# A change to a kernel

A Trainium2 kernel in raw Bass. Each change is traced through the code before it is run; then its result is given, and at the end why.

## The inputs

From the reference program:

~~~python
D_MODEL = 1024
BATCH = 1
SEQ = 1024
DEPTH = 2
GRID_W = 64
CTX_LEN = 256
EPS = 1e-6
NEG = -1e30
Q_BLOCK = 128
ROPE_DIM = 64
ROPE_THETA = 10000.0
A_HEADS = 8
A_KV_HEADS = 2
A_HEAD_DIM = ROPE_DIM
A_WINDOW = 128
B_HEADS = 4
B_HEAD_DIM = ROPE_DIM
C_HEADS = 4
C_Q_RANK = 256
C_KV_RANK = 128
C_NOPE_DIM = 128
C_ROPE_DIM = ROPE_DIM
C_V_DIM = 128
D_HEADS = 8
D_HEAD_DIM = 64
D_WIN_ROWS = 8
D_WIN_COLS = 16
MIX_EVEN = A_HEADS * A_HEAD_DIM + B_HEADS * 2 * B_HEAD_DIM
MIX_ODD = C_HEADS * C_V_DIM + D_HEADS * D_HEAD_DIM
EVEN_SPLITS = (A_HEADS * A_HEAD_DIM, A_KV_HEADS * A_HEAD_DIM, A_KV_HEADS * A_HEAD_DIM, B_HEADS * 2 * B_HEAD_DIM, B_HEADS * 2 * B_HEAD_DIM, B_HEADS * 2 * B_HEAD_DIM, MIX_EVEN)
ODD_SPLITS = (C_Q_RANK, C_KV_RANK, C_ROPE_DIM, D_HEADS * D_HEAD_DIM, D_HEADS * D_HEAD_DIM, D_HEADS * D_HEAD_DIM, MIX_ODD)
IN_EVEN = sum(EVEN_SPLITS)
IN_ODD = sum(ODD_SPLITS)
DEPTH_2 = 1
PLE_DIM = 256
HEAD_DIM = 64
ATTN_WIDTH = D_MODEL // 2
SSM_GROUP = 16
def setup_inputs(seed=0):
    out = dict(first_inputs(seed))
    for name, value in second_inputs(seed + 1).items():
        if name != "x":
            out[name + "_2"] = value
    return out
def setup_inputs(seed=0):
    import zlib
    import numpy as np
    out = dict(_drawn_inputs(seed))
    spreads = {}
    factors = {'ev_norm_g': 8.0,
     'ev_b_ada': 3.395,
     'ev_a_sink': 8.0,
     'ev_b_lambda': 8.0,
     'ev_b_subln_g': 8.0,
     'od_norm_g': 8.0,
     'od_b_ada': 4.978,
     'od_c_q_norm_g': 8.0,
     'od_c_kv_norm_g': 8.0,
     'od_d_rpb': 8.0,
     'final_norm_g': 3.056,
     'mix_norm_2': 8.0,
     'q_norm_2': 8.0,
     'k_norm_2': 8.0,
     'lambda_re_2': 64.0,
     'lambda_im_2': 55.016,
     'log_dt_2': 57.976,
     'b_re_2': 64.0,
     'b_im_2': 64.0,
     'c_re_2': 64.0,
     'c_im_2': 64.0,
     'b_glu_2': 40.836,
     'ple_norm_2': 64.0,
     'p_2': 2.893,
     'w_ple_gate_2': 4.329,
     'w_ple_proj_2': 2.895}
    for name, (base, spread) in spreads.items():
        noise = np.random.default_rng([zlib.crc32(name.encode()), seed]).standard_normal(out[name].shape)
        drawn = base * np.exp(spread * noise) if base else spread * noise
        out[name] = jnp.asarray(drawn.astype(out[name].dtype))
    for name, factor in factors.items():
        out[name] = (out[name] * factor).astype(out[name].dtype)
    return out
~~~

## The kernel

This version passes the check below. Parts that the changes do not touch are left out, as marked.

~~~python
import math
from contextlib import ExitStack
import numpy as np
import concourse.bass as bass
from concourse import mybir
F32 = mybir.dt.float32
ACT = mybir.ActivationFunctionType
ALU = mybir.AluOpType
AX_X = mybir.AxisListType.X
P = 128
D = 1024
KC = D // P
S = 1024
# ... lines 14 to 43 left out
    mult = dilated_multiplicity(delta)
# ... lines 45 to 87 left out
def build(nc, io, out):
    x, ctx_in = io["x"][0], io["ctx"][0]
    ctx = ExitStack()
    with ctx:
        def sb(name, n, dt=F32):
            return ctx.enter_context(nc.sbuf_tensor(name, [P, n], dt))
        def sem(name):
            return ctx.enter_context(nc.semaphore(name))
        dram = lambda name, shape: nc.dram_tensor(name, shape, F32, kind="Internal").ap()
        x_mid = dram("x_mid", [S + L, D])
        x_out = dram("x_out", [S, D])
        x_mix = dram("x_mix", [S, D])
        y_window = dram("y_window", [P, 4, S + L])
        inverse_window = dram("inverse_window", [8, S + L])
        y_even = dram("y_even", [S + L, D])
        y_grid = dram("y_grid", [P, 4, S])
        inverse_grid = dram("inverse_grid", [8, S])
# ... lines 105 to 111 stand in the diff
        end_weights = dram("end_weights", [P, 4096])
        out_weights = dram("out_weights", [2, P, 2304])
        rotations = dram("rotations", [P, 4096])
        toeplitz = dram("toeplitz", [16, 32, P])
        rpb_table = dram("rpb_table", [8, 8, 31, 24])
        hT = sb("hT", KC * (S + L))
        RQ = sb("RQ", 16384)
        RW = sb("RW", 2 * 4096)
        RP = sb("RP", 7168)
        RX = sb("RX", 3 * 1024)
# ... lines 122 to 131 left out
        hT3 = hT[:, :].rearrange("p (k t) -> p k t", k=KC)
# ... lines 133 to 207 left out
        s_bglu = sem("glu_bias_loaded")
        s_wglu = sem("glu_weights_loaded")
# ... lines 210 to 216 stand in the diff
        s_yglu = sem("ssm_output_ready")
        s_yssm = sem("ssm_output_stored")
# ... lines 219 to 222 left out
        s_pw = sem("embedding_weights_loaded")
# ... lines 224 to 264 left out
        def new_weights(src, k, ncols, slot=None):
            if slot is None:
                slot = (len(slot_weights[0]) + len(slot_weights[1])) % 2
            before = slot_weights[slot][-1] if slot_weights[slot] else None
            weights.append({"src": src, "k": k, "c": ncols, "last": None, "slot": slot, "loads": 1,
                            "before": before, "nth": len(slot_weights[slot])})
            slot_weights[slot].append(len(weights) - 1)
            return len(weights) - 1
        def kview(ap):
            return ap.rearrange("(k p) c -> p k c", p=P)
        def w_buf(n):
            w = weights[n]
            o, home = (w["slot"] % 2 * 4096, RW) if w["slot"] < 2 else ((w["slot"] - 2) * 4096, RQ)
            return home[:, o:o + w["k"] * w["c"]].rearrange("p (k c) -> p k c", k=w["k"])
        def wait_weights(eng, n):
            eng.wait_ge(s_w[weights[n]["slot"]], 16 * weights[n]["loads"] * (weights[n]["nth"] + 1))
# ... lines 281 to 284 left out
        def plan_ada_chunk(a):
            j = len(a["w"]) + (0 if a["part"] == "cols" else 4)
            step = {"n": None, "fill": None, "turned": []}
            if len(a["w"]) < a["chunks"]:
                first = a["layer"] == 0 and a["part"] == "cols"
                n = new_weights(kview(a["w_ada"][:, j * 512:(j + 1) * 512]), KC, 512, slot=2 + j if first else None)
# ... lines 291 to 305 left out
        def plan_groups(tiles, gain, modulated, by_columns=False):
# ... lines 307 to 309 left out
                g = {"tiles": tiles[at:at + n], "first": xn_count[0] + at, "after": None, "gain": gain, "mod": modulated,
                     "j": 1 if tiles[at] >= NT else 0, "by_columns": by_columns, "fills": [None] * KC, "planned": 0, "side": None}
# ... lines 312 to 336 left out
        def plan_proj(src, k, ncols, kind, tiles, dst, side="dve", turns=0, lhs=None, gain=None, y=None, turned_by=None,
                      back=False, hooks=None, jobs={}, needs={}, w=None, beside=None, beside_at={}, ahead=None, ahead_at=None,
                      absorb_at={}):
# ... lines 340 to 364 left out
                r["tiles"].append(j)
# ... lines 366 to 382 left out
        def new_columns(w, pieces):
            seven_slabs[0] += 1
            return {"n": None, "w": w, "pieces": pieces, "ready": 4 * seven_slabs[0]}
# ... lines 386 to 423 left out
        def plan_seven(kind, src, tiles, dst, plain, pieces, sums_at, first_at, y=None, gain=None, back=False, turned_by=None, ahead=(),
                       ahead_sums=None, in_classes=False):
# ... lines 426 to 445 left out
                r["tiles"].append(j)
# ... lines 447 to 462 left out
                r["tiles"] += [a, b]
            if kind == "gate":
                y_free[first:] = [(s_stage, j["st"] + 1) for j in r["tiles"]]
# ... lines 466 to 468 left out
        def plan_across(src, dst, columns, sums_at, first_at, y, inverse, context, back, ahead=()):
# ... lines 470 to 652 left out
                r["tiles"].append({"t": t, "m": [None, None], "x": new_x(), "xn": xn_count[0] + i, "rq": None, "rq2": None, "at": i,
                                   "turned": None})
            def turn_later(i):
                r["tiles"][i]["turned"] = turn.new("act")
# ... lines 657 to 663 left out
                pair = {"at": p, "tiles": r["tiles"][2 * p:2 * p + 2], "quads": [None, None]}
                r["pairs_out"].append(pair)
                for name in ("rq", "rq2") if kind == "final" else ("rq",):
                    for j in pair["tiles"]:
# ... lines 668 to 673 left out
                        for i, j in enumerate(pair["tiles"]):
# ... lines 675 to 708 left out
            r["tiles"] = [{"t": t, "m": main.new("dve"), "hook": None, "jobs": jobs.get(t, []), "now": now.get(t, []),
                           "needs": {4: gs[1], 8: gs[2]}.get(t)} for t in tiles]
            for j in r["tiles"]:
# ... lines 712 to 714 left out
                    r["tiles"][i]["f"] = turn.new("act")
                    r["tiles"][i]["st"] = new_stage(r["tiles"][i]["f"])
# ... lines 717 to 735 left out
            return local + [{"at": at, "k0": S, "w": L, "add": None}], tiles
# ... lines 737 to 764 left out
        at = lambda home, *cs: [home[:, c:c + 1024] for c in cs]
        columns = [at(RQ, 10240, 11264, 12288, 13312), at(RQ, 14336, 15360) + at(RX, 0, 1024)]
# ... lines 767 to 819 left out
        columns = [[RQ[:, 9216 + 1024 * i:10240 + 1024 * i] for i in range(4)],
                   [RQ[:, 13312 + 1024 * i:14336 + 1024 * i] for i in range(3)] + [RP[:, 6144:7168]]]
        stages.append(plan_crossed([kview(wo[:, 448:960]), kview(wo[:, 960:1472])], [qdT, kdT], columns,
                                   [RP[:, c:c + 2048] for c in (0, 2048, 4096, 0)], RS[:, 768:1024]))
        stages.append(plan_seven("copy", kview(wo[:, 1472:1984]), with_ctx, vd, 2,
                                 [RP[:, 4096 + 1024 * i:5120 + 1024 * i] for i in range(3)], RP[:, 0:4096], RS[:, 768:1024]))
# ... lines 826 to 844 left out
        at = lambda home, *cs: [home[:, c:c + 1024] for c in cs]
        columns = [at(RX, 0, 1024) + at(RQ, 12288, 13312), at(RQ, 14336, 8192, 9216, 11264)]
        stages.append(plan_seven("gate", kview(wo[:, 1984:2496]), tokens, yT2[:, 0:4, :], 2, at(RQ, 8192, 9216, 11264),
                                 *gate_homes, (y_odd, 0), back=True))
        stages.append(plan_across(kview(wo[:, 2496:3008]), yT2[:, 4:8, :], columns, *gate_homes, y_grid, inverse_grid, False, True))
        out_pieces = [[RQ[:, c:c + 1024] for c in cs] for cs in ((8192, 9216, 11264), (12288, 13312, 14336))]
        out_groups = [((2, 1, 0), 0, 2), ((2, 1, 1), 0, 2), ((2, 1, 2), 0, 2), ((3, 0, 2), 0, 2)]
        stages.append(plan_out_pairs(io["od_w_out"][0], tokens, yT2, x_mid, x_out, "final", 2, False, out_groups,
# ... lines 853 to 860 left out
        stages += [prep,
                   plan_proj(kview(w2[:, 1024:1536]), KC, 512, "copy", tokens[:4], vl, side="act",
                             jobs=turns_mix, needs={0: gs[0]}),
                   plan_proj(kview(w2[:, 2048:2560]), KC, 512, "ssm_in", tokens, u_ssm, side="act", lhs="h8",
                             hooks={1: "c", 2: "end", 5: "toeplitz"}, needs={0: gs[1]}),
                   ]
        stages[-2]["tiles"][2]["turned_behind"] = (1, 3, 5, 7)
        stages[-2]["tiles"][3]["turned_behind"] = (0, 2, 4, 6)
        mask_dilated = RM[:, 0:832]
        far_values = [[RX[:, 512 * i:512 * i + 512] for i in range(4)],
                      [RX[:, 2048:2560], RX[:, 2560:3072], RP[:, 3072:3584], RP[:, 3584:4096]]]
# ... lines 872 to 878 left out
                pieces = [{"at": 0, "k0": P * key_tiles[0], "w": w, "far": far, "add": mask_dilated[:, end - w:end]}]
# ... lines 880 to 884 left out
        stages += [plan_seven(kind, kview(w2[:, c:c + 512]), ts, dst_j, 0, homes[j % 2], RP[:, 0:4096], YR[:, 0:256],
# ... lines 886 to 894 left out
        ssm = {"kind": "ssm", "gates": [], "attention": [], "send": [], "quads": []}
        gate_w = [new_weights(kview(w2[:, c:c + 512]), KC, 512) for c in (2560, 1536)]
        def plan_gate():
            n = len(ssm["gates"])
# ... lines 899 to 906 stand in the diff
            view = home.rearrange("p (i k t) -> p i k t", i=4, k=4)
            gate_rows.append(new_rows(None, *block, [view[:, i] for i in range(4)]))
            gate_rows[-1]["n"] = gate_w[1]
        def plan_gate_quad(g, b):
            q = new_quad(token_columns[g], gate_rows[1 - b])
            weights[gate_w[1]]["last"] = q["p3"]
            q["halves"] = []
            for j in (1, 0):
                n = len(ssm["gates"])
                e = {"n": n, "w": gate_w[1], "a": n - 8, "b": 2 * b + j, "tok": slice(512 * g, 512 * g + 512)}
                ssm["attention"].append(e)
                ssm["gates"].append(e)
                q["halves"].append(e)
            ssm["quads"].append(q)
# ... lines 921 to 936 left out
        ssm["columns"], ssm["rows"] = token_columns, gate_rows
# ... lines 938 to 940 left out
        gated_columns = RQ[:, 4096:8192].rearrange("p (k t) -> p k t", k=4)
        def product_of(i):
            return gated_columns[:, :, P * i:P * i + P], product_turned(i)
# ... lines 944 to 946 left out
        mix_pieces = [[hT3[:, 4 * j:4 * j + 4, 512 + 256 * i:768 + 256 * i] for i in range(3)] for j in range(2)]
        mix_groups = [((2, 0, 2), 0, 2), ((2, 1, 0), 0, 2), ((2, 1, 2), 0, 2), ((3, 0, 0), 0, 2)]
        stages.append(plan_out_pairs(io["w_out_2"][0], tokens, None, x_out, x_mix, "plain", 3, False, mix_groups,
                                     mix_pieces, last_sums_at))
        gs = stages[-1]["groups"]
        out_mix = stages[-1]
        ple = {"kind": "ple", "w": [], "tiles": [], "pairs_ple": [], "slabs": [], "order": []}
        for j in range(2):
            n = new_weights(kview(io["w_ple_gate_2"][0][:, 512 * j:512 * j + 512]), KC, 512)
# ... lines 956 to 958 left out
        ple["tiles"] = [{"t": t, "x": new_x(), "fg": [None, None], "fp": [None, None], "jobs": [[], []]} for t in tokens]
        for p in range(4):
            pair = {"at": p, "tiles": ple["tiles"][2 * p:2 * p + 2], "quads": [None, None]}
            ple["pairs_ple"].append(pair)
            if p:
                pair["rows"] = new_rows(hT3, 2 * p, 2 * p + 1, last_sums_at(p))
            for c in range(2):
                if p == 0:
                    for i, j in enumerate(pair["tiles"]):
# ... lines 968 to 972 left out
                else:
                    pair["quads"][c] = new_quad(ple["slabs"][c], pair["rows"])
                    for i in (1, 0):
                        pair["tiles"][i]["fp"][c] = main.new("dve")
# ... lines 977 to 981 left out
        for i, st in enumerate(stages):
# ... lines 983 to 985 left out
        def xn_slot(i):
            return RP[:, (i % 7) * 1024:(i % 7 + 1) * 1024]
# ... lines 988 to 990 left out
            if i < out_even["tiles"][0]["x"]:
# ... lines 992 to 1027 left out
        w_proj = RQ[:, 10240:12288].rearrange("p (k c) -> p k c", k=2)
# ... lines 1029 to 1035 left out
                    for j in s["tiles"]:
# ... lines 1037 to 1050 left out
        last_norm = all_stages[1]["tiles"][-1]["xn"]
        row_m = RM[:, 0:1024]
        bank_o = psum[:, 7, :]
        def pair_turned(c):
            return RP[:, 5120 + c % 4 * 512:5632 + c % 4 * 512]
        def turned_diff(u, ch):
            if ch["home"]:
                return RS[:, 512 + 256 * (u["at"] % 2):768 + 256 * (u["at"] % 2)]
            return RP[:, 5120 + 1024 * (u["at"] % 2):6144 + 1024 * (u["at"] % 2)]
# ... lines 1060 to 1062 left out
        def turned_half(ch, half):
            at = 5120 + ch["c"] % 4 * 512
            v = RP[:, at:at + P * len(ch["tiles"])].rearrange("p (i q) -> p i q", q=P)
# ... lines 1066 to 1083 left out
        def normed_out(g, k, src):
            t0, n = g["tiles"][0] * P, len(g["tiles"]) * P
            if not g["by_columns"] or t0 >= S:
                return hT3[:, k, t0:t0 + n], src
            o = hT3[:, k, 0:S].rearrange("p (b r c) -> p r b c", b=8, r=16)[:, t0 // 64:(t0 + n) // 64]
# ... lines 1089 to 1094 left out
        end_turned = RP[:, 0:4096].rearrange("p (r j n) -> p r j n", r=16, j=2)
        ca = [v.rearrange("p (r t c) -> p r t c", r=16, t=9) for v in (RQ[:, 8192:10496], RP[:, 4096:6400])]
# ... lines 1097 to 1099 left out
        rot_made = [RP[:, 2048 * i:2048 * i + 2048].rearrange("p (r m) -> p r m", r=16) for i in range(2)]
# ... lines 1101 to 1103 left out
        vst = [v.rearrange("p (r m) -> p r m", r=16) for v in (RX[:, 0:2048], RP[:, 4096:6144])]
        xst = [RQ[:, 12288 + 2048 * i:14336 + 2048 * i].rearrange("p (r m) -> p r m", r=16) for i in range(2)]
# ... lines 1106 to 1112 stand in the diff
            return RQ[:, 12288 + 512 * (i % 2):12800 + 512 * (i % 2)]
        def y_tile(i):
# ... lines 1115 to 1131 left out
        def _(sp):
            row = lambda ap, n: ap.rearrange("(a n) -> a n", a=1).broadcast_to([P, n])
            for n in range(n_weights):
# ... lines 1135 to 1154 left out
                if n == even_cols["w"][3]:
                    sp.dma_start(w_buf(f)[:, 4:KC, :], weights[f]["src"][:, 4:KC, :]).then_inc(s_w[weights[f]["slot"]], 16)
                if n in even_cols["w"]:
                    for i in range(2):
                        sp.dma_start(w_buf(n)[:, :, 256 * i:256 * i + 256], w["src"][:, :, i, :]).then_inc(s_w[w["slot"]], 16)
                elif n != f:
                    sp.dma_start(w_buf(n), w["src"]).then_inc(s_w[w["slot"]], 16)
# ... lines 1162 to 1166 left out
                j = ple["tiles"][i]
# ... lines 1168 to 1171 left out
                sp.wait_ge(s_final[r], 32 * len(range(r, len(ple["tiles"]), 4)))
        @block.gpsimd
        def _(gp):
            xs_stored = [0, 0, 0, 0]
            def load_x(j, src, need_xn=None):
                s = j["x"] % 4
                if xs_stored[s]:
                    gp.wait_ge(s_xs[s], xs_stored[s])
                gp.dma_start(x_slot(j["x"]), src).then_inc(s_x[s], 16)
# ... lines 1181 to 1184 left out
            def load_y_and_gate(j):
                i, t = j["at"], j["t"]
                rows = slice(t * P, (t + 1) * P)
                if i >= 3:
                    turn.wait_full(gp, out_mix["tiles"][i - 3]["turned"])
                n = t
                gp.wait_ge(s_gstore[n % 3], 16 * (n // 3 + 1))
                gp.dma_start(y_tile(i), y_ssm[rows, :]).then_inc(s_yg[i % 3], 16)
                gp.dma_start(gate_tile(i), gate_2[rows, :]).then_inc(s_yg[i % 3], 16)
# ... lines 1194 to 1212 left out
            for si, st in enumerate(stages):
                k = st["kind"]
                if k == "norm":
                    for j in st["tiles"]:
# ... lines 1217 to 1233 left out
                elif k == "ssm_prep":
                    turn.wait_drained(gp, prep["wt"][-1])
                    gp.dma_start(end_weights, RP[:, 0:4096]).then_inc(s_kept[0], 16)
                    gp.wait_ge(s_ca, 1)
                    gp.dma_start(out_weights[0], RQ[:, 8192:10496]).then_inc(s_kept[1], 16)
                    gp.dma_start(out_weights[1], RP[:, 4096:6400]).then_inc(s_kept[1], 16)
# ... lines 1240 to 1243 left out
                    for i in [q["rows"]["after"] for q in dilated_queries["seven"][:2]]:
                        gp.dma_start(rotations[:, 2048 * i:2048 * i + 2048], RP[:, 2048 * i:2048 * i + 2048]).then_inc(s_kept[3 + i], 16)
# ... lines 1246 to 1250 left out
                        gp.wait_ge(s_xn, out_odd["tiles"][-1]["xn"] + 1)
# ... lines 1252 to 1283 left out
                        gp.tensor_scalar(slots[:, 2 * (u["at"] % 3):2 * (u["at"] % 3) + 2, u["w"]],
                                         sink[:, 2 * u["hp"]:2 * u["hp"] + 2], 1.0, None, ALU.mult).then_inc(s_sink, 1)
# ... lines 1286 to 1348 left out
                elif k == "gate":
                    for j in st["tiles"]:
# ... lines 1351 to 1355 left out
                        gp.dma_start(RP[:, 512 * (g % 4):512 * (g % 4) + 512],
# ... lines 1357 to 1359 left out
                elif k in ("gated", "final", "plain"):
# ... lines 1361 to 1372 left out
                    if k == "final":
                        main.wait_drained(gp, att_grid["inverses"])
# ... lines 1375 to 1386 stand in the diff
                        if i >= 1 and i + 3 < len(ts):
                            gp.wait_ge(s_xn, ts[i - 1]["xn"] + 1)
                            load_x(ts[i + 3], src_of(ts[i + 3]))
                        if st["gated_here"] and i == 1:
                            load_y_and_gate(ts[7])
                elif k == "ssm":
# ... lines 1393 to 1399 left out
                    gp.memset(RP[:, 0:4096], 0.0).then_inc(s_loc0, 1)
# ... lines 1401 to 1408 left out
                    def attention_step(ins):
                        products[0] += 1
                        ins.then_inc(s_att_step, 1)
                        gp.wait_ge(s_att_step, products[0])
                    def load_attention(e):
                        i = e["a"] % 2
                        gp.dma_start(att_y[i], y_dil[:, e["b"], e["tok"]]).then_inc(s_att[i], 16)
                        for lane in range(2):
                            head = 2 * e["b"] + lane
                            gp.dma_start(att_inverse[i][64 * lane:64 * lane + 64, :],
                                         inverse_dil[head:head + 1, e["tok"]].broadcast_to([64, 512])).then_inc(s_att[i], 16)
                    def store_gate(e):
                        n, a, slot = e["n"], e["a"], stage_slot(e["n"])
                        if a is None:
                            main.wait_drained(gp, e["m"])
                            gp.dma_start(gate_2[e["t"] * P:(e["t"] + 1) * P, :], slot).then_inc(s_gstore[n % 3], 16)
                            return
                        y = att_y[a % 2]
# ... lines 1427 to 1438 stand in the diff
                    load_attention(st["attention"][1])
                    for e in st["gates"][:8]:
                        store_gate(e)
                    gp.wait_ge(s_ssm, 1)
                    gp.dma_start(wglu, kview(io["w_glu_2"][0])).then_inc(s_wglu, 16)
                    for e in st["gates"][8:12]:
# ... lines 1445 to 1460 stand in the diff
                    for i, j in enumerate(ts):
                        if i < 4:
                            gp.wait_ge(s_xn, out_mix["tiles"][4 + i]["xn"] + 1)
                        else:
                            gp.wait_ge(s_final[i % 4], 32 * (i // 4))
                        load_x(j, x_mix[j["t"] * P:(j["t"] + 1) * P, :])
        @block.tensor
        def _(pe):
            def lhs_of(kind, t, k):
                if kind == "h":
                    return hT3[:, k, t * P:(t + 1) * P]
                if kind == "h8":
                    return hT3[:, k, t:S:8]
# ... lines 1474 to 1483 left out
                    for i in range(len(g["tiles"])):
# ... lines 1485 to 1531 left out
                    last = pe.transpose(turn.bank(f)[:, b * P:(b + 1) * P], y_tile(j["at"])[:, P * b:P * b + P], ident[:, :])
# ... lines 1533 to 1573 left out
                main.wait_drained(pe, latent_in["tiles"][3]["absorb"][-1])
# ... lines 1575 to 1680 left out
                for j in st["tiles"][:4]:
# ... lines 1682 to 1686 left out
                    for j in st["tiles"][:2]:
# ... lines 1688 to 1691 left out
                    for j in st["tiles"][2:4]:
# ... lines 1693 to 1697 left out
                for j in st["tiles"]:
# ... lines 1699 to 1704 left out
                        turns = [(st["tiles"][i], None) for i in j["now"]] + [(None, job) for job in j["jobs"]]
# ... lines 1706 to 1723 left out
            for si, st in enumerate(stages):
# ... lines 1725 to 1729 left out
                    unturned = (st, st["tiles"][-1])
                    later += [(turn, j["f"]) for j in st["tiles"][-2:]] + [(main, st["tiles"][-1]["m"])]
                elif k in ("gated", "final", "plain"):
                    pending += later
                    later.clear()
                    ts = st["tiles"]
                    def turn_embedding(k, half, f):
                        pe.wait_ge(s_p, 16)
                        turn.wait_free(pe, f)
                        for q in range(4):
                            last = pe.transpose(turn.bank(f)[:, q * P:(q + 1) * P],
# ... lines 1741 to 1747 stand in the diff
                        for c in range(2):
                            if pair["at"]:
# ... lines 1750 to 1752 left out
                                    turn_groups(st["jobs"].get((pair["at"], c, spot), []))
                                if st["gated_here"] and c == 0:
                                    for j in pair["tiles"]:
                                        turn.wait_drained(pe, j["turned"])
                                    if pair["at"] == 2:
                                        pe.wait_ge(s_late, 4)
                                seven_products(pair["quads"][c], turn_some)
                                continue
                            wait_weights(pe, st["w"][c])
                            ahead = 0
                            if c == 0 and k in gated_until:
                                for i, j in enumerate(pair["tiles"]):
# ... lines 1765 to 1770 left out
                            for i, j in enumerate(pair["tiles"]):
                                f = j["m"][c]
                                if st["gated_here"]:
# ... lines 1774 to 1792 left out
                elif k == "crossed":
                    settle()
                    wait_weights(pe, st["w"][1])
                    for b, f in enumerate(st["context"]):
                        main.wait_free(pe, f)
                        for kk in range(KC):
                            last = pe.matmul(main.bank(f)[:, 0:L], w_buf(st["w"][1])[:, kk, b * P:(b + 1) * P], hT3[:, kk, S:S + L],
# ... lines 1800 to 1802 left out
                    for q in st["quads"]:
                        seven_products(q, lambda spot: None)
                    later += [(main, st["context"][2]), (main, st["quads"][-1]["p3"])]
                elif k == "across":
                    settle()
                    wait_weights(pe, st["w"])
                    for b, f in list(enumerate(st["context"]))[st["ahead"]:]:
                        main.wait_free(pe, f)
                        for kk in range(KC):
                            last = pe.matmul(main.bank(f)[:, 0:L], w_buf(st["w"])[:, kk, b * P:(b + 1) * P], hT3[:, kk, S:S + L],
# ... lines 1813 to 1815 left out
                    for i, q in enumerate(st["quads"]):
# ... lines 1817 to 1822 left out
                elif k == "direct":
                    settle()
                    n = st["w"]
                    main.wait_drained(pe, latent_in["tiles"][5]["absorb"][-1])
                    src = {"h": hT3, "cq": cqT, "ckv": ckvT}[st["rhs"]]
# ... lines 1828 to 1882 left out
                            turn.wait_drained(pe, st["tiles"][3 if k == "kv_window" else 0]["f"])
                            unit_scores(j["ahead"], j["ahead"]["pieces"], (0, 1))
                    if k == "latent_in":
                        pending.append((turn, st["tiles"][-3]["f"]))
# ... lines 1887 to 1920 left out
                        fs = [(main, st["tiles"][-1]["m"])]
# ... lines 1922 to 1924 left out
                        copied += fs[:-1] + [(main, st["tiles"][-1]["beside"][-1]["m"])]
# ... lines 1926 to 1943 left out
                            for i, (lane, at, kt) in enumerate(ch["tiles"]):
# ... lines 1945 to 1949 left out
                                    if i == len(ch["tiles"]) - 1:
# ... lines 1951 to 1953 left out
                        for i, (lane, at, _) in enumerate(ch["tiles"]):
# ... lines 1955 to 1967 left out
                        for i, (lane, at, kt) in enumerate(ch["tiles"]):
# ... lines 1969 to 1995 left out
                            for i, (lane, at, kt) in enumerate(ch["tiles"]):
# ... lines 1997 to 2078 left out
                elif k == "ssm":
# ... lines 2080 to 2098 left out
                    gates = list(st["gates"])
# ... lines 2100 to 2162 left out
                            turn_product(out_mix["tiles"][spot - 1])
                    seven_products(st["quads"][3], product_behind)
                elif k == "ple":
                    pe.wait_ge(s_pw, 16)
                    turn.wait_drained(pe, out_mix["embedded"][1, 1])
                    wait_group(out_mix["groups"][0])
                    def embedding_product(j, c):
                        f, tok = j["fp"][c], slice(j["t"] * P, (j["t"] + 1) * P)
# ... lines 2171 to 2175 left out
                    for pair in st["pairs_ple"]:
                        if pair["at"] == 2:
                            wait_group(out_mix["groups"][1])
                        for c in range(2):
                            if pair["at"]:
                                seven_products(pair["quads"][c], lambda spot: None)
                                for j in pair["tiles"][::-1]:
# ... lines 2183 to 2185 left out
                            for j in pair["tiles"]:
                                f, tok = j["fg"][c], slice(j["t"] * P, (j["t"] + 1) * P)
# ... lines 2188 to 2306 left out
        def vector_ssm(dve, st, step, sig, drained, fence, mark, combined_weights, combined_rows, gate_quad):
# ... lines 2308 to 2311 left out
            tmp = RP[:, 6144:7168]
# ... lines 2313 to 2344 left out
            main.wait_drained(dve, st["gates"][7]["m"])
            dve.wait_ge(s_inverses["dilated"], 16)
            for i in range(4):
                combined_weights(st["columns"][0], i)
            combined_rows(st["rows"][0])
            def second_rows(spot):
# ... lines 2351 to 2361 stand in the diff
                    f = st["glu"][s]
                    main.wait_full(dve, f)
# ... lines 2364 to 2370 left out
            gate_quad(st["quads"][2], lambda spot: None)
# ... lines 2372 to 2376 left out
            gate_quad(st["quads"][3], gated_tile)
        @block.vector
        def _(dve):
# ... lines 2380 to 2438 left out
                    n = len(g["tiles"]) * P
# ... lines 2440 to 2553 left out
            def combined_weights(slab, i):
                w = slab["w"]
                b11, b12, b21, b22 = w[:, 0:4, 0:256], w[:, 0:4, 256:512], w[:, 4:8, 0:256], w[:, 4:8, 256:512]
                t1, t2, t3, t4 = weight_sums(slab)
                if i == 0:
                    if slab["n"] is not None:
                        wait_weights(dve, slab["n"])
                    last = tt(t3, b22, b12, ALU.subtract)
                elif i == 1:
                    last = tt(t2, t3, b11, ALU.add)
                elif i == 2:
                    last = tt(t4, b21, t2, ALU.subtract)
                else:
                    last = tt(t1, b12, b11, ALU.subtract)
                sig(last, s_weight_sums)
                fence()
# ... lines 2570 to 2622 left out
            def out_pairs(st, product):
                plain, ts_ = st["gated_here"], st["tiles"]
# ... lines 2625 to 2634 left out
                def rows_normed(pair):
                    for j in pair["tiles"]:
                        rq = j["rq2"] if final else j["rq"]
                        dve.wait_ge(s_rstd, rq + 1)
# ... lines 2639 to 2645 stand in the diff
                def rows_final(pair):
                    for j in pair["tiles"]:
# ... lines 2648 to 2653 left out
                    product(ts_[2])
                for p, pair in enumerate(pairs):
# ... lines 2656 to 2663 stand in the diff
                                f = j["m"][c]
                                main.wait_full(dve, f)
# ... lines 2666 to 2670 left out
                                if i == 0:
                                    for n in range(3):
                                        combined_weights(st["slabs"][c], n)
                                    if c == 0 and not plain:
                                        combined_rows(pairs[1]["rows"])
                                else:
                                    combined_weights(st["slabs"][c], 3)
                                    if c == 0 and plain:
                                        rows_combined(pairs[1])
                        else:
# ... lines 2681 to 2692 left out
                            q = pair["quads"][c]
# ... lines 2694 to 2698 left out
                    for j in pair["tiles"]:
# ... lines 2700 to 2728 left out
            def seven_sums(st, p, nxt, pieces, to_turn, g):
# ... lines 2730 to 2737 left out
                def between(spot):
# ... lines 2739 to 2742 left out
                    for s, i in pieces:
                        combined_weights(s, i)
# ... lines 2745 to 2771 left out
            for si, st in enumerate(stages):
                k = st["kind"]
                if k == "norm":
                    for j in st["tiles"][1:4:2]:
                        first_squares(j)
                    for j in st["tiles"][:4]:
# ... lines 2778 to 2787 left out
                            for j in st["tiles"][4:7]:
# ... lines 2789 to 3174 left out
                elif k == "ssm":
                    def gate_quad(q, spots):
# ... lines 3177 to 3184 stand in the diff
                        quarters(q, so_a, so_b, first_at, lambda: free(for_a), lambda: free(for_b), spots)
                        mark(s_att_sum)
                        last_quarter(q, so_a)
                        mark(s_att_sum)
                    vector_ssm(dve, st, step, sig, drained, fence, mark, combined_weights, combined_rows, gate_quad)
                elif k == "ple":
# ... lines 3191 to 3199 left out
                    for p, pair in enumerate(pairs):
                        a, b = pair["tiles"]
                        for c in range(2):
                            if p == 0:
                                for i, j in enumerate(pair["tiles"]):
# ... lines 3205 to 3207 left out
                                    if i == 0:
                                        for n in range(3):
                                            combined_weights(st["slabs"][c], n)
                                        if c == 0:
                                            combined_rows(pairs[1]["rows"])
                                    else:
                                        combined_weights(st["slabs"][c], 3)
# ... lines 3215 to 3219 left out
                            q = pair["quads"][c]
# ... lines 3221 to 3229 left out
        def _(act):
# ... lines 3231 to 3264 left out
            def turned(st, j):
# ... lines 3266 to 3268 left out
                tok = slice(t * P, (t + 1) * P)
# ... lines 3270 to 3362 left out
            for si, st in enumerate(stages):
# ... lines 3364 to 3398 left out
                elif k in ("gated", "final", "plain"):
                    if k == "gated":
                        act.wait_ge(s_mod, 3)
                    if st["gated_here"]:
                        for c in range(2):
                            for i in range(2):
                                f = st["embedded"][i, c]
                                turn.wait_full(act, f)
                                turn.consumed(fn(pT[i][:, 512 * c:512 * c + 512], turn.bank(f), ACT.Copy), f)
                                if c == 0:
                                    product_out(st["tiles"][2 + i])
                        for i in range(3):
                            act.wait_ge(s_gstore[i], 16 * len(range(i, 12, 3)))
                        act.wait_ge(s_late, 4)
                    def out_rows(pair):
                        for name in ("rq", "rq2") if k == "final" else ("rq",):
                            for j in pair["tiles"]:
                                first = k == "final" and name == "rq"
                                counts[first] += 1
# ... lines 3418 to 3420 left out
                    for pair in st.get("pairs_out", [])[1:]:
                        for c in range(2):
                            f = pair["quads"][c]["p1"]
# ... lines 3424 to 3432 left out
                elif k == "crossed":
# ... lines 3434 to 3437 left out
                    for q in st["quads"]:
                        main.wait_full(act, q["p1"])
                        main.consumed(fn(st["first_at"], main.bank(q["p1"])[:, 0:256], ACT.Copy), q["p1"])
                elif k == "across":
# ... lines 3442 to 3448 left out
                    for q in st["quads"]:
# ... lines 3450 to 3674 left out
                elif k == "ssm":
# ... lines 3676 to 3678 left out
                    def gate_out():
# ... lines 3680 to 3682 left out
                        if n >= 3:
                            act.wait_ge(s_gstore[n % 3], 16 * (n // 3))
                        main.consumed(fn(stage_slot(n), main.bank(e["m"]), ACT.Silu), e["m"])
                    gates = list(st["gates"])
# ... lines 3687 to 3750 left out
~~~

## The check

Each version is built for the chip and then run in the instruction-level simulator with its race detector on. The run must end, and the outputs must be finite and agree with the reference within bounds. A version can fail by a data race, a semaphore race, a deadlock, NaN or inf, wrong values, a read of memory that it has not written, or a refusal by the build. The simulator fills memory that was never written with NaN and refuses most reads of bytes that still belong to an earlier tile.

## Change 1, to the kernel above

~~~diff
--- before.py
+++ after.py
@@ -105,7 +105,6 @@
         y_odd = dram("y_odd", [S, D])
         y_dil = dram("y_dil", [P, 4, S])
         inverse_dil = dram("inverse_dil", [8, S])
-        gated_dil = dram("gated_dil", [P, 4, 512])
         gate_2 = dram("gate_2", [S, 512])
         y_ssm = dram("y_ssm", [S, 512])
         c_ordered = dram("c_ordered", [2, 2, 8, 16, 2, 64])
@@ -210,7 +209,6 @@
         s_gstore = [sem(f"block2_gate{i}_stored") for i in range(3)]
         s_att = [sem(f"attention_columns{i}_loaded") for i in range(2)]
         s_att_step = sem("attention_columns_step")
-        s_columns = sem("gated_columns_loaded")
         s_late = sem("gated_columns_ready")
         s_att_sum = sem("attention_gate_summed")
         s_att_silu = sem("attention_gate_silu_ready")
@@ -899,8 +897,8 @@
             e = {"n": n, "w": gate_w[0], "m": main.new("act"), "a": None, "t": n}
             ssm["gates"].append(e)
             weights[e["w"]]["last"] = e["m"]
-        token_columns = [new_columns(hT3[:, :, 512 * g:512 * g + 512], [RP[:, c:c + 1024] for c in at])
-                         for g, at in enumerate(((4096, 5120, 6144), (0, 1024, 2048)))]
+        token_columns = [new_columns(hT3[:, :, 512 * g:512 * g + 512], [RP[:, c:c + 1024] for c in (4096, 5120, 6144)])
+                         for g in range(2)]
         gate_rows = []
         for b, home in ((1, gate[:, 0:2048]), (0, RQ[:, 2048:4096])):
             block = [w_buf(gate_w[1])[:, :, 256 * b + P * j:256 * b + P * j + P] for j in range(2)]
@@ -1106,7 +1104,7 @@
         locT = RP[:, 0:4096].rearrange("p (g c) -> p g c", g=32)
         ca8 = [RQ[:, 2048 * i:2048 * i + 2048].rearrange("p (r c) -> p r c", r=16) for i in range(2)]
         y_loc = RQ[:, 8192:12288].rearrange("p (s c) -> p s c", s=8)
-        glT = RQ[:, 4096:8192].rearrange("p (k t) -> p k t", k=4)
+        glT = RP[:, 0:4096].rearrange("p (k t) -> p k t", k=4)
         wglu = RX[:, 0:2048].rearrange("p (k c) -> p k c", k=4)
         b_glu = RM[:, 512:1024]
         def glu_slot(i):
@@ -1375,12 +1373,13 @@
                         gp.dma_start(row_m, io["final_norm_g"].rearrange("(a n) -> a n", a=1).broadcast_to([P, D])).then_inc(s_mask, 16)
                     ts = st["tiles"]
                     gp.wait_ge(s_xn, ts[0]["xn"])
-                    for i in range(4):
+                    for i in range(2 if st["gated_here"] else 0, 4):
                         load_x(ts[i], src_of(ts[i]))
                     for i, j in enumerate(ts):
                         if st["gated_here"] and i == 0:
-                            for n in range(3, 7):
+                            for n in range(4, 7):
                                 load_y_and_gate(ts[n])
+                            gp.dma_start(w_proj, kview(io["w_ple_proj_2"][0])).then_inc(s_pw, 16)
                         gp.wait_ge(s_res, res_seen[0] + 1)
                         res_seen[0] += 1
                         store_x(j, st["dst"][j["t"] * P:(j["t"] + 1) * P, :])
@@ -1427,12 +1426,8 @@
                         gp.wait_ge(s_att[a % 2], 48 * (a // 2 + 1))
                         attention_step(gp.tensor_tensor(y, y, att_inverse[a % 2], ALU.mult))
                         gp.wait_ge(s_att_silu, a + 1)
-                        if a < 4:
-                            attention_step(gp.tensor_tensor(slot, slot, y, ALU.mult))
-                            gp.dma_start(gated_dil[:, e["b"], :], slot).then_inc(s_gstore[n % 3], 16)
-                        else:
-                            gp.tensor_tensor(gated_columns[:, e["b"], e["tok"]], slot, y, ALU.mult).then_inc(s_late, 1)
-                            gp.wait_ge(s_late, a - 3)
+                        gp.tensor_tensor(gated_columns[:, e["b"], e["tok"]], slot, y, ALU.mult).then_inc(s_late, 1)
+                        gp.wait_ge(s_late, a + 1)
                         if a + 2 < 8:
                             load_attention(st["attention"][a + 2])
                     load_attention(st["attention"][0])
@@ -1445,16 +1440,16 @@
                         store_gate(e)
                     gp.wait_ge(s_yglu, 1)
                     gp.dma_start(y_ssm.rearrange("(m s) c -> m s c", s=8), y_loc).then_inc(s_yssm, 16)
-                    for n in (9, 10, 11):
-                        gp.wait_ge(s_gstore[n % 3], 16 * (n // 3 + 1))
-                    gp.dma_start(gated_columns[:, :, 0:512], gated_dil).then_inc(s_columns, 16)
                     gp.wait_ge(s_yssm, 16)
                     for j in out_mix["tiles"][0:3]:
                         load_y_and_gate(j)
+                    for j in out_mix["tiles"][0:2]:
+                        load_x(j, x_out[j["t"] * P:(j["t"] + 1) * P, :])
                     gp.dma_start(p_nat, io["p_2"][0, 0].rearrange("(t p) c -> p t c", p=P)).then_inc(s_p, 16)
-                    store_gate(st["gates"][12])
-                    gp.dma_start(w_proj, kview(io["w_ple_proj_2"][0])).then_inc(s_pw, 16)
-                    for e in st["gates"][13:]:
+                    for e in st["gates"][12:14]:
+                        store_gate(e)
+                    load_y_and_gate(out_mix["tiles"][3])
+                    for e in st["gates"][14:]:
                         store_gate(e)
                 elif k == "ple":
                     ts = st["tiles"]
@@ -1741,7 +1736,7 @@
                                                 p_nat[:, 4 * half + q, k * P:(k + 1) * P], ident[:, :])
                         turn.written(last)
                     if st["gated_here"]:
-                        pe.wait_ge(s_columns, 16)
+                        pe.wait_ge(s_late, 4)
                     for pair in st.get("pairs_out", []):
                         if pair["at"] == (0 if k == "final" else 1):
                             settle()
@@ -2351,11 +2346,9 @@
                 if spot == 0:
                     combined_rows(st["rows"][1])
             gate_quad(st["quads"][0], second_rows)
-            def second_columns(spot):
-                if spot == 0:
-                    for i in range(4):
-                        combined_weights(st["columns"][1], i)
-            gate_quad(st["quads"][1], second_columns)
+            gate_quad(st["quads"][1], lambda spot: None)
+            for i in range(4):
+                combined_weights(st["columns"][1], i)
             dve.wait_ge(s_bglu, 16)
             for s in range(9):
                 if s < 8:
@@ -2639,7 +2632,7 @@
                         sig(ts(xn_slot(j["xn"]), x_slot(j["x"]), rstd[:, rq % 8, 0:1], None, ALU.mult), s_xn)
                 def rows_combined(pair):
                     if plain:
-                        dve.wait_ge(s_columns, 16)
+                        dve.wait_ge(s_late, 4)
                         for j in pair["tiles"]:
                             turn.wait_drained(dve, j["turned"])
                     combined_rows(pair["rows"])
@@ -2656,8 +2649,8 @@
                     a, b = pair["tiles"]
                     if plain and p == 1:
                         for i in range(3):
-                            dve.wait_ge(s_gstore[i], 16 * len(range(i, 12, 3)))
-                        dve.wait_ge(s_late, 4)
+                            dve.wait_ge(s_gstore[i], 16 * len(range(i, 8, 3)))
+                        dve.wait_ge(s_late, 8)
                     for c in range(2):
                         if p == 0:
                             for i, j in enumerate(pair["tiles"]):
@@ -3177,8 +3170,8 @@
                         (for_b, for_a), first_at = q["halves"], cos_t[:, 0:256]
                         def free(e):
                             n = e["n"]
-                            if n == 15:
-                                dve.wait_ge(s_late, 1)
+                            if n >= 11:
+                                dve.wait_ge(s_late, n - 10)
                             else:
                                 dve.wait_ge(s_gstore[n % 3], 16 * (n // 3))
                         so_a, so_b = stage_slot(for_a["n"]), stage_slot(for_b["n"])
~~~

### Trace

1. The diff in order.
- DRAM `gated_dil` and semaphore `s_columns` are removed.
- `token_columns[0]` and `[1]` now share the pieces RP 4096:7168. Slab 1 formerly used RP 0:3072.
- `glT` moves from RQ 4096:8192 to RP 0:4096.
- In the out stage with `gated_here`, GpSimd preloads only x tiles 2 and 3 there. It also loads y/gate for tiles 4 to 6 (formerly 3 to 6) and `w_proj`.
- `store_gate`: every attention gate a = 0..7 writes `gated_columns` directly and adds 1 to `s_late`. The DMA to `gated_dil`, with its `s_gstore` increment for a < 4, is gone.
- The GpSimd tail loses three `s_gstore` waits and the `gated_columns` reload. It gains early x loads for tiles 0 and 1 and a y/gate load for tile 3 between gates 13 and 14.
- PE waits `s_late` >= 4 instead of `s_columns`.
- DVE combines slab 1 after quad 1. `rows_combined` waits `s_late` >= 4. Pair 1 waits 16 * len(range(i, 8, 3)) and `s_late` >= 8. `free(e)` uses `s_late` >= n - 10 for n >= 11.

2. Leftover uses of removed names. The diff replaces both `s_columns` waits (PE and `rows_combined`) and drops the only printed increment. The only printed user of `gated_dil` was the store and load pair, now gone. No printed name is left dangling.

3. `s_late` totals. Gates 8 to 15 have a = n - 8 = 0..7. Each product adds 1, then `gp.wait_ge(s_late, a + 1)` holds GpSimd until it lands. The values are therefore 1, 2, ..., 8, one increment in flight at a time. A wait for 4 means gates 8 to 11 are written, which is token group 0 of `gated_columns` for both blocks of halves. That replaces the reload of columns 0:512.

4. Stage slots in `free`. The slots rotate by 3.
- n = 8 waits `s_gstore[2]` >= 32: gates 2 and 5 give 32.
- n = 9 waits `s_gstore[0]` >= 48: gates 0, 3, 6 give 48.
- n = 10 waits `s_gstore[1]` >= 48: gates 1, 4, 7 give 48.
- n = 11 reuses the slot of gate 8 and waits `s_late` >= 1.
- n = 14 waits 4 (gate 11), and n = 15 waits 5 (gate 12).
Each value is exactly the last user of that slot, so DVE is correctly gated.

5. Who increments `s_gstore` now? In `store_gate`, the branch `if a is None:` issues the DMA to `gate_2` with `.then_inc(s_gstore[n % 3], 16)`. That covers n = 0..7 only. The second incrementer was `gp.dma_start(gated_dil[:, e["b"], :], slot).then_inc(s_gstore[n % 3], 16)` for a < 4, n = 8..11, and it is deleted. The totals before were:
- s_gstore[0]: n = 0, 3, 6, 9, giving 64.
- s_gstore[1]: n = 1, 4, 7, 10, giving 64.
- s_gstore[2]: n = 2, 5, 8, 11, giving 64.
After the change:
- s_gstore[0]: n = 0, 3, 6, giving 48.
- s_gstore[1]: n = 1, 4, 7, giving 48.
- s_gstore[2]: n = 2, 5, giving 32.

6. Every other printed wait on `s_gstore` (step 4 has those in `free`) against those totals.
- `load_y_and_gate` uses n = t, with t up to 7. The largest is n = 7: `s_gstore[1]` >= 48. It is met. n = 6 needs 48 on semaphore 0, also met; n = 5 needs 32 on semaphore 2, met.
- ACT `gate_out` waits 16 * (n // 3). For n up to 7 this is at most 32, met.
- DVE pair 1: len(range(0, 8, 3)) = 3, len(range(1, 8, 3)) = 3, len(range(2, 8, 3)) = 2, so 48, 48, 32. Met exactly.
- ACT in the out stage, which no hunk touches: `for i in range(3): act.wait_ge(s_gstore[i], 16 * len(range(i, 12, 3)))`. len(range(0, 12, 3)) = 4, so it asks 64 on semaphore 0. Only 48 arrive. Semaphore 1 asks 64 against 48, and semaphore 2 asks 64 against 32.

7. Could that ACT wait be skipped, or fed by something else? It stands under `if st["gated_here"]:` in the branch `elif k in ("gated", "final", "plain"):`. The same flag guards the changed GpSimd and DVE lines for `out_mix`, so ACT executes it. It follows the two-by-two loop copying `pT` and precedes `out_rows`. Could an omitted line supply the missing 16? The previous version's thresholds of 64 for n = 9, 10, 11 were filled exactly by the 12 printed stores, four per semaphore. No printed line shows a further source, and the diff adds none. Semaphore 0 stays at 48, and ACT never passes the wait.

8. What depends on ACT after this point? The copies of `p1` banks for the quads come next, with `out_rows` behind the first of them. DVE's `rows_normed` waits `s_rstd`, and `seven_products` on PE needs drained banks. The following `ple` stage then cannot complete either. Even by itself ACT's block would not end, so the run stops.

9. Does the new tile 3 load introduce an earlier cycle? `load_y_and_gate(tiles[3])` waits for `tiles[0]["turned"]` to be full. PE turns that product inside `seven_products(st["quads"][3], product_behind)`, and DVE makes it through `gated_tile` in quad 3. The quad 3 slots need `s_late` 4 and 5, and gates 12 and 13 are handled by GpSimd before the load, giving 6. Gates 14 and 15, which follow, are not needed by the first turned product on the printed lines. No cycle appears there.

10. Shared slab pieces. `combined_weights(st["columns"][1], i)` now runs after `gate_quad(st["quads"][1], ...)`. DVE's own queue is in order, and quad 1's products must be full for DVE to sum them, so PE has finished reading slab 0. Slab 1 then lives through the GLU loop. `tmp = RP[:, 6144:7168]` overlaps its third piece; whether the loop uses `tmp` falls in omitted lines and stays open.

11. `glT` in RP 0:4096 shares its home with `locT` and the later `xn_slot` 0 to 3. Slab 1 no longer sits there, so that overlap is gone. The ordering against the last `locT` read is in omitted PE lines. The early `load_x` of two tiles may meet `wglu` in RX 0:2048, but the out-stage `x_slot` mapping is also left out. Neither gives a printed fault.

12. Weighing. The ACT wait for 64 on a semaphore that ends at 48 is certain on every schedule. The RP and RX overlaps are only possible and rest on unseen lines. The forecast is a hang in the second block's output stage: ACT stops before `out_rows`, and the others then stop behind it.

Verdict before the run: it deadlocks (chance of passing: 3 in 100).

### Result

The version deadlocked.

~~~text
DeadlockException: Deadlock detected!
simulate(): machine quiescent with 5 timeline(s) still parked — deadlock:
  Core 0: ACT is stuck at I-24583 (EventSemaphore, just before kernel.py:3418): block2_gate0_stored (Sem198) is 48 and must be >= 64. Everything found on this core that adds to it has run; PL I-891 (DMACopy, kernel.py:1423) is the last in program order.
  Core 0: SP is stuck at I-168 (DMACopy, kernel.py:1159): main_full (Sem100) is 1440 and must be >= 1471. PE I-13657 (Matmult, kernel.py:1507) would add 1, but comes 8 instructions after I-13648, where PE is stuck; 99 more instructions would add to it.
  Core 0: PE is stuck at I-13648 (EventSemaphore, just before kernel.py:1527): gated_y_ready (Sem212) is 4 and must be >= 5. DVE I-20978 (TensorTensor, kernel.py:2794) would add 1, but comes 3 instructions after I-20973, where DVE is stuck; 3 more instructions would add to it.
  Core 0: PL is stuck at I-1010 (EventSemaphore, just before kernel.py:1178): normed_tile_ready (Sem143) is 28 and must be >= 29. DVE I-20980 (TensorScalarPtr, kernel.py:2632) would add 1, but comes 4 instructions after I-20973, where DVE is stuck; 7 more instructions would add to it.
  Core 0: DVE is stuck at I-20973 (EventSemaphore, just before kernel.py:2569): main_read_act (Sem101) is 216 and must be >= 217. ACT I-24585 (Activation, kernel.py:3418) would add 1, but comes 2 instructions after I-24583, where ACT is stuck; 15 more instructions would add to it.
~~~

## Trying a fix

Steps 5 to 7 found it: ACT parks before kernel.py:3418 with block2_gate0_stored at 48, asking 64. The untouched ACT wait needs range(i, 8, 3), as DVE has; its `s_late` wait is raised to 8 too, for gates 8 to 15. PE's `s_late` wait at pair 2 kept the same stale 4; token group 1 needs 8.

~~~diff
--- before.py
+++ after.py
@@ -1751,5 +1751,5 @@
                                         turn.wait_drained(pe, j["turned"])
                                     if pair["at"] == 2:
-                                        pe.wait_ge(s_late, 4)
+                                        pe.wait_ge(s_late, 8)
                                 seven_products(pair["quads"][c], turn_some)
                                 continue
@@ -3402,6 +3402,6 @@
                                     product_out(st["tiles"][2 + i])
                         for i in range(3):
-                            act.wait_ge(s_gstore[i], 16 * len(range(i, 12, 3)))
-                        act.wait_ge(s_late, 4)
+                            act.wait_ge(s_gstore[i], 16 * len(range(i, 8, 3)))
+                        act.wait_ge(s_late, 8)
                     def out_rows(pair):
                         for name in ("rq", "rq2") if k == "final" else ("rq",):
~~~

ACT now asks 48, 48 and 32, exactly what gates 0 to 7 store, and 8 on `s_late`. GpSimd is already past all eight products when it parks at 1178, so neither wait for 8 can hang. PE's wait covers the second half of `gated_columns`. The remaining risk is a race or slot overlap in the output or embedding stage that the hang hid, around the moved x and `w_proj` loads; their homes are partly unprinted. Chance of passing: 85 in 100.

The patched version passed the check.

The pass confirms that ACT's counts of 48, 48 and 32 are reachable and that the two waits for 8 do not hang; the patched version was not run on a chip. It cures the fault and keeps the whole change. ACT's `s_late` wait was not tested alone. Whether ACT needs 8 rather than 4 stays open, as what it overwrites is left out. The hidden race that the forecast feared did not appear.

## Why change 1 failed

A wait for at least a count above the highest value that the semaphore reaches never passes; that is arithmetic in the code. Before the change, the `gated_dil` stores of gates 8 to 11 filled the part of ACT's count that now has no source. A chip would hang too (not run), since the Trainium skill's "Debugging Trainium Hangs" lists unsatisfiable semaphore waits among the usual causes.

The trace in hindsight. Steps 5 and 6 decided it by recounting the final values and setting them against the untouched ACT wait, and step 7 showed that ACT executes that wait.

Step 9's doubt is settled: Pool ran past the tile 3 load and the remaining gates into the output stage. Steps 10 and 11 left the RP and RX overlaps open on omitted lines. The patched version keeps those placements and met no race in the simulator, which settles nothing about the chip.

Step 3's recount of `s_late` to 8 also bears on PE's untouched wait for 4 at pair 2, which the trace did not take up. It could not hang, but by itself it no longer covered token group 1 of `gated_columns`.

To carry over. When a change deletes a DMA or other instruction that increments a semaphore, recount the semaphore's final value and compare it with every wait on it across all engines, including waits that the diff does not touch.
